# A change to a kernel

A Trainium2 kernel in Tile. Each change is traced through the code before it is run; then its result is given, and at the end why.

## The inputs

From the reference program:

~~~python
D_MODEL = 1024
BATCH = 1
SEQ = 512
DEPTH = 2
GRID_W = 64
CTX_LEN = 256
CONV_WIDTH = 512
CONV_TAPS = 3
HG_WIDTH = 512
HG_HEADS = 4
HG_HEAD_DIM = HG_WIDTH // HG_HEADS
MIX_WIDTH = CONV_WIDTH + HG_WIDTH
PROJ_WIDTH = 3 * CONV_WIDTH + 5 * HG_WIDTH
PROJ_SPLITS = (CONV_WIDTH, 2 * CONV_WIDTH, 3 * CONV_WIDTH, 3 * CONV_WIDTH + HG_WIDTH, 3 * CONV_WIDTH + 2 * HG_WIDTH, 3 * CONV_WIDTH + 3 * HG_WIDTH, 3 * CONV_WIDTH + 4 * HG_WIDTH)
CTX_STATE_LO = 3 * CONV_WIDTH + HG_WIDTH
CTX_STATE_HI = 3 * CONV_WIDTH + 4 * HG_WIDTH
CHUNK = 16
N_GROUPS = 4
EXPERTS_PER_GROUP = 8
N_EXPERTS = N_GROUPS * EXPERTS_PER_GROUP
TOP_K = 2
D_EXPERT = 512
ROUTE_BLOCK = 128
N_MOD = 6
NORM_EPS = 1e-6
kernel_name = 'hybrid_conv_hgrn2_hmoe_dit'
_first_inputs = setup_inputs
_narrow_inputs = setup_inputs
~~~

The reference program's inputs, by name, type and shape:

~~~text
x: float32 [1, 512, 1024]
c: float32 [1, 1024]
ctx: float32 [1, 256, 1024]
c_ctx: float32 [1024]
norm_w: float32 [2, 2, 1024]
w_ada: float32 [2, 1024, 6144]
b_ada: float32 [2, 6144]
w_in: float32 [2, 1024, 4096]
conv_w: float32 [2, 3, 512]
conv_norm_w: float32 [2, 512]
hg_lb: float32 [2, 2, 512]
hg_norm_w: float32 [2, 128]
w_out: float32 [2, 1024, 1024]
w_rg: float32 [2, 1024, 4]
b_rg: float32 [2, 4]
w_re: float32 [2, 1024, 32]
b_re: float32 [2, 32]
w_e_gu: float32 [2, 32, 1024, 1024]
w_e_down: float32 [2, 32, 512, 1024]
final_norm_w: float32 [1024]
~~~

## The kernel

This version passes the check below. Parts that the changes do not touch are left out, as marked.

~~~python
import math
from contextlib import ExitStack
import concourse.bass as bass
import concourse.tile as tile
from concourse import mybir
from concourse.bass import ds
from concourse._compat import with_exitstack
F32 = mybir.dt.float32
F32R = mybir.dt.float32r
I32 = mybir.dt.int32
BF = mybir.dt.bfloat16
AF = mybir.ActivationFunctionType
# ... lines 13 to 16 left out
D = 1024
# ... lines 18 to 26 left out
class Backbone:
    def __init__(self, tc, io, out, dbg=None):
        self.tc, self.nc, self.io, self.out, self.dbg = tc, tc.nc, io, out, dbg or {}
    def setup(self, consts, tmp, ps, dram, stp):
        nc, io = self.nc, self.io
        self.modr = [dram.tile([2, 6 * D], F32, name=f"modr{l}") for l in range(2)]
        self.rows = rows = tmp.tile([128, 128], F32, name="rows")
        nc.gpsimd.memset(rows, 0.0)
        q = nc.sync
        def put(r, src):
            q.dma_start(rows[r:r + src.shape[0], :], src)
# ... lines 38 to 53 left out
        nc.tensor.transpose(pt[:, :128], rows, self.ident)
# ... lines 55 to 91 left out
    def setup_router(self, consts, tmp):
# ... lines 93 to 153 left out
        for l in range(2):
# ... lines 155 to 174 left out
            self.rankb.append(b)
# ... lines 176 to 180 left out
            st["ps"] = ps.tile([128, 512], F32, name="ada", bufs=1)
# ... lines 182 to 194 left out
            nc.tensor.matmul(st["ps"][32 * j:32 * j + 32, :], self.sT[:, k, :], w[:, 512 * j:512 * j + 512],
                             start=k == 0, stop=k == 7)
# ... lines 197 to 199 left out
        nc.vector.tensor_add(row, st["ps"], row)
# ... lines 201 to 217 left out
    def rstd(self, pool, ss, n, width, bufs=2):
# ... lines 219 to 232 left out
    def modulated(self, l, i, H, src, pool):
        nc = self.nc
        s = 0 if i < 4 else 1
        sl = slice(128 * i, 128 * i + 128)
# ... lines 237 to 246 left out
        for h in range(2):
            mh = m[:, 4 * h:4 * h + 4, :]
            if l:
                nc.scalar.copy(H[h][:, :, 0, sl], mh)
# ... lines 251 to 274 left out
    def split_w(self, src, pool, nat=False, eng=None):
# ... lines 276 to 280 left out
        nc.scalar.copy(W[:, 0], w)
# ... lines 282 to 285 left out
    def proj_T(self, W, H, ps, ctx=True):
        nc = self.nc
        for t in ((slice(0, 384), slice(384, 768)) if ctx else (slice(0, 512),)):
# ... lines 289 to 295 left out
    def proj_N(self, W, H, i, ps, group=range(4)):
        nc = self.nc
        pa = ps.tile([128, 512], F32, name="acc", bufs=3)
        t = slice(128 * i, 128 * i + 128)
# ... lines 300 to 320 left out
    def head(self, l, hd, K2, Q2, Dk, q, Vn, SG, pool, hg, ps):
# ... lines 322 to 346 left out
        def merged(b):
            KM = pool.tile([128, TQ], F32, name="tmp", bufs=3)
            nc.scalar.copy(vw(KM[:], 0, [[2 * b, TQ // (2 * b)], [b, 2], [1, b]]), half(Kv, TOK, 0, TQ, b))
# ... lines 350 to 384 left out
        nc.scalar.copy(vw(Av, 0, [[640, 4], [1, 128]]), PA[:, 0, :].rearrange(n3, a=4))
        if not last:
            nc.scalar.copy(vw(Acv, 0, [[384, 2], [1, 128]]), PA[:, 1, :256].rearrange(n3, a=2))
        for r in range(4):
            rr = slice(32 * r, 32 * r + 32)
# ... lines 390 to 400 left out
        nc.scalar.copy(vw(Av, 128, [[1280, 2], [384, 2], [1, 128]]),
                       PA[:, 0, :].rearrange("p (a c b) -> p a c b", a=2, c=2))
        if not last:
            nc.scalar.copy(vw(Acv, 128, [[128, 2], [1, 128]]), PA[:, 1, :256].rearrange(n3, a=2))
# ... lines 405 to 410 left out
        for e in range(2):
            nc.scalar.copy(vw(Av, 1024 * e + 256 * (1 - e), [[512, 2], [1, 256]]), PA[:, e, :].rearrange(n3, a=2))
        hs = slice(128 * hd, 128 * hd + 128)
# ... lines 414 to 419 left out
        nc.scalar.copy(KT, PT)
# ... lines 421 to 426 left out
        nc.scalar.copy(S0, PT[:, :256])
# ... lines 428 to 448 left out
    def conv(self, l, cb, H, YC, CS, wcol, pool, wp, ps):
        nc = self.nc
        last = l == 1
        T = SEQ if last else TOK
        t = YC[:, cb, :T]
        W = self.split_w(wcol(4 + cb), wp)
        for p, r in self.proj_T(W, H, ps, not last):
            nc.scalar.copy(t[:, r], p)
# ... lines 457 to 498 left out
    def mixer(self, l, ps, st, ms):
# ... lines 500 to 502 left out
        T = 128 * nt
# ... lines 504 to 507 left out
        with pool("hy", "right") as hy, pool("wp", "right") as wp, pool("sg", "right") as sgp:
# ... lines 509 to 515 left out
            Vn = vnp.__enter__().tile([128, 6, 512], F32, name="Vn")
# ... lines 517 to 519 left out
            def val(W, i):
                nc.scalar.copy(Vn[:, i, :], self.proj_N(W, H, i, ps))
            with pool("p0", "right") as p0:
# ... lines 523 to 532 left out
                else:
                    W = nat(6, range(2), nc.vector)
                    with tc.manual_schedule(engines={mybir.EngineType.DVE}):
# ... lines 536 to 553 left out
            hg = hgp.__enter__()
            with pool("p1", "right") as p1:
# ... lines 556 to 560 left out
                pa = pap.__enter__()
                def background(n):
                    for _ in range(n):
                        if ada:
                            self.ada_step(*ada.pop(0), ast, pa, ps, nc.scalar, 2)
# ... lines 566 to 606 left out
                pap.__exit__(None, None, None)
                chain(3)
                hgp.__exit__(None, None, None)
                vnp.__exit__(None, None, None)
                if l == 0:
                    self.stp.__exit__(None, None, None)
# ... lines 613 to 626 left out
    def spread(self, t, out, ps):
        nc = self.nc
        n = t.shape[0]
        for h in range(0, n, 4):
# ... lines 631 to 634 left out
            nc.scalar.copy(out[:, 128 * h:128 * h + 512], p)
    def modrow(self, l, s, m):
        return self.modr[l][s:s + 1, m * D:(m + 1) * D]
    def split_c(self, l, YC, Yc):
# ... lines 639 to 641 left out
        for g0 in range(0, nt, n):
            sl = slice(128 * g0, 128 * (g0 + n))
# ... lines 644 to 648 left out
    def split_h(self, l, SG, Yh, ps):
# ... lines 650 to 652 left out
        for g0 in range(0, nt, n):
            sl = slice(128 * g0, 128 * (g0 + n))
# ... lines 655 to 664 left out
    def proj_out(self, l, hy, sgp, SG, YC, CS, p2, wp, ps):
# ... lines 666 to 687 left out
        def bc(s, m, name, c=slice(0, D), bufs=1):
# ... lines 689 to 700 left out
        for g, h in ((0, 0), (0, 1), (1, 0)):
            if h == 1:
                W.append(wo(1, 0))
            elif g == 1:
                W.append(wo(1, 1))
            for s, tiles in streams:
                m2 = bc(s, 2, "m2", slice(512 * h, 512 * h + 512), 2)
                for i in tiles:
                    part(g, h, i, W[0], m2)
            W.pop(0)
        w3 = hy.tile([128, 3, 2, D], F32, name="HA")
        w1 = hy.tile([128, 2, D], F32, name="YC")
        self.pre.append(self.load_chunks(32 * l + self.static[l][1], range(4), [w3[:, 0], w3[:, 1], w3[:, 2], w1]))
        hTs = [wp.tile([128, 8, 128], F32, name="raw", bufs=self.raw_bufs) for _ in range(2)]
        rows = {}
        for s, tiles in streams:
            m2 = bc(s, 2, "m2", slice(512, 1024), 2)
# ... lines 718 to 720 left out
            for i in tiles:
                rows[i] = (m2, ab[:, 0], ab[:, 1])
        def chain(i, rs):
            x = self.X[:, i, :]
            t1 = W3[:, i % 3, :]
            nc.vector.scalar_tensor_tensor(t1, x, rs, rows[i][1], op0=OP.mult, op1=OP.mult)
            nc.vector.tensor_add(t1, t1, rows[i][2])
            nc.sync.dma_start(self.h2[128 * i:128 * i + 128, :], t1)
            hT = hTs[i % 2]
            for hh in range(2):
# ... lines 731 to 734 left out
                nc.scalar.copy(hT[:, 4 * hh:4 * hh + 4, :], pt.rearrange("p (k t) -> p k t", k=4))
# ... lines 736 to 740 left out
            nc.scalar.copy(lt, pl[:, :128])
# ... lines 742 to 746 left out
        for i in range(nt + 2):
            if i < nt:
                part(1, 1, i, W[0], rows[i][0])
# ... lines 750 to 758 left out
        self.pre.append(self.load_chunks(32 * l + self.static[l][2], (0,), [w3[:, 2]]))
    def route(self, l, pool, ps):
# ... lines 761 to 833 left out
        stat = self.static[l]
        ns = len(stat)
        sl = slice(stat[0], stat[0] + ns)
# ... lines 837 to 892 left out
        slot, blk = pf[:, 1], pf[:, 0]
# ... lines 894 to 916 left out
        of = T([1], p=32)
# ... lines 918 to 927 left out
        pg = T([nt])
        nc.vector.reduce_sum(pg, eg.rearrange("p (a b) -> p a b", b=4), axis=AX)
        nc.vector.reciprocal(pg, pg)
# ... lines 931 to 934 left out
        tt(self.G[:, 0, :nt], pg, den, OP.mult)
# ... lines 936 to 964 left out
        rows = T([3, 32])
        nc.vector.tensor_copy(rows, rk[:, 128:224].rearrange("p (v e) -> p v e", v=3))
        base, room, fl = rows[:, 0], rows[:, 1], rows[:, 2]
# ... lines 968 to 970 left out
        w = tt(AP_[:, 0], pos, bt(room), OP.is_ge)
# ... lines 972 to 978 left out
        nc.scalar.copy(self.pf[:, :, :, :nt], pf)
# ... lines 980 to 990 left out
        for n, k, f in self.pairs[l]:
            for h in range(2):
                pr = slice(64 * h, 64 * h + 64)
                s_ = slice(f + h, f + h + 2 * k - 1, 2)
# ... lines 995 to 1004 left out
        for n, k, f in self.pairs[l]:
            for h in range(2):
                pr = slice(64 * h, 64 * h + 64)
                nc.vector.tensor_copy(self.gt128[pr, :, n:n + k], self.gt64[pr, :, f + h:f + h + 2 * k - 1:2])
        yield
    def load_chunks(self, e, which, tiles, q=None):
# ... lines 1011 to 1013 left out
        i = slice(e, e + 1) if isinstance(e, int) else ds(e, 1)
# ... lines 1015 to 1020 left out
    def ring(self, n=6):
        out = []
        for _ in range(n):
            pool, name = self.slots.pop(0)
            self.slots.append((pool, name))
            out.append(pool.tile([128, 2, D], F32, name=name))
# ... lines 1027 to 1029 left out
    def scatter(self, yb, idx, rows):
        nc = self.nc
        st = nc.gpsimd.indirect_dma_start(
            out=rows, out_offset=bass.IndirectOffsetOnAxis(ap=idx, axis=0), in_=yb, in_offset=None,
            bounds_check=rows.shape[0] - 1, oob_is_err=False)
        for o in self.scats:
            self.tc.declare_no_dep(st.ins, o.ins, reason="each row is written by one block")
        self.scats.append(st)
    def gather(self, xb, idx, rows):
        self.nc.gpsimd.indirect_dma_start(
            out=xb, out_offset=None, in_=rows, in_offset=bass.IndirectOffsetOnAxis(ap=idx, axis=0),
            bounds_check=rows.shape[0] - 1, oob_is_err=False)
# ... lines 1042 to 1044 left out
    def rows_in(self, kind, idx, xb, pool, ps):
# ... lines 1046 to 1050 left out
        xT = []
        for a in range(0, w // 128, 4):
# ... lines 1053 to 1056 left out
            t = pool.tile([128, 4, 128], F32, name="xT", bufs=self.xT_bufs)
            nc.vector.tensor_copy(t[:, :n].rearrange("p a b -> p (a b)"), pt[:, :128 * n])
            xT.append(t)
        q = w // 128
        return [xT[(k % q) // 4][:, k % q % 4, kind * (k // q):kind * (k // q) + kind] for k in range(8)]
    def gate_up(self, kind, xT, c, gu, pg):
        nc = self.nc
        f = 128 // kind
        for k in (2 * c, 2 * c + 1):
            st, sp = k == 0, k == 7
            if f == 1:
                for u in range(2):
                    nc.tensor.matmul(pg[u], xT[k], gu[:, k % 2, 512 * u:512 * u + 512], start=st, stop=sp)
            else:
                w = D // f
                for u in range(f):
                    nc.tensor.matmul(pg[kind * u:kind * u + kind, :w], xT[k], gu[:, k % 2, w * u:w * u + w],
                                     start=st, stop=sp)
    def activate(self, kind, pg, pool, ps):
        nc = self.nc
        hT = pool.tile([128, 4, 128], F32, name="hT", bufs=2)
        if kind == 128:
            h = pool.tile([128, 512], F32, name="au", bufs=2)
            nc.scalar.activation(h, pg[0], AF.Sigmoid)
            nc.vector.tensor_mul(h, pg[0], h)
            nc.vector.tensor_mul(h, pg[1], h)
# ... lines 1083 to 1085 left out
            nc.scalar.copy(hT.rearrange("p a b -> p (a b)"), pt)
            return [hT[:, k, :] for k in range(4)]
        f = 128 // kind
        w = D // f
        au = pool.tile([128, 512], F32, name="au", bufs=2)
        nc.scalar.copy(au[:, :w], pg[:, :w])
        pt = ps.tile([128, 512], F32, name="pS", bufs=2)
        for j in range(w // 128):
            nc.tensor.transpose(pt[:, 128 * j:128 * j + 128], self.every_other(au, j), self.ident)
        pv = pt[:, :w].rearrange("p (j u s) -> p j u s", u=2, s=64)
        hT = vw(hT[:], 0, [[64, w // 128], [1, 64]])
        nc.scalar.activation(hT, pv[:, :, 0, :], AF.Sigmoid)
        nc.vector.tensor_mul(hT, pv[:, :, 0, :], hT)
        nc.vector.tensor_mul(hT, pv[:, :, 1, :], hT)
        if f == 2:
            return [hT[:, k, :] for k in range(4)]
        return [hT[:, k % 2, 32 * (k // 2):32 * (k // 2) + 32] for k in range(4)]
    def down(self, kind, hT, dn, idx, pool, ps, last=False):
        nc = self.nc
        f = 128 // kind
        w = D // f
        if len(idx) == 2:
            return self.down_here(kind, hT, dn, idx, pool, ps, last)
        idx, g0, g1 = idx
        def scale(pr, o, c):
            nc.scalar.activation(ms[pr, :o], self.m5s[pr, 1, c], AF.Copy, scale=g1[pr])
            nc.vector.scalar_tensor_tensor(ms[pr, :o], self.m5s[pr, 0, c], g0[pr], ms[pr, :o], op0=OP.mult, op1=OP.add)
        if f == 1:
            for h in range(2):
                c = slice(512 * h, 512 * h + 512)
                ms = pool.tile([128, 512], F32, name="au", bufs=2)
                scale(slice(0, 128), 512, c)
                py = ps.tile([128, 512], F32, name="acc", bufs=3)
                for k in range(4):
                    nc.tensor.matmul(py, hT[k], dn[k // 2][:, k % 2, c], start=k == 0, stop=k == 3)
                yb = pool.tile([128, 512], F32, name="ys", bufs=4)
                nc.vector.tensor_mul(yb, py, ms)
                self.scatter(yb, idx[h], self.yb.rearrange("t (f d) -> (t f) d", f=2))
            return
        ms = pool.tile([128, 512], F32, name="au", bufs=2)
        for u in range(f):
            scale(slice(kind * u, kind * u + kind), w, slice(w * u, w * u + w))
        yb = pool.tile([128, 512], F32, name="ys", bufs=4)
        py = ps.tile([128, 512], F32, name=self.py[0], bufs=self.py[1])
        for k in range(4):
            for u in range(f):
                nc.tensor.matmul(py[kind * u:kind * u + kind, :w], hT[k], dn[k // 2][:, k % 2, w * u:w * u + w],
                                 start=k == 0, stop=k == 3)
        nc.vector.tensor_mul(yb[:, :w], py[:, :w], ms[:, :w])
        self.scatter(yb[:, :w], idx, self.yb.rearrange("t (f d) -> (t f) d", f=f))
    def down_here(self, kind, hT, dn, idx, pool, ps, last):
        nc = self.nc
        tok, gate = idx
        f = 128 // kind
        w = D // f
        grp = self.groups.setdefault(kind, [])
        e = len(grp)
        if not grp:
            self.YB.append(self.YB.pop(0))
            self.into[kind] = self.YB[-1]
        YB = self.into[kind]
        grp.append(tok)
        if len(grp) == f:
            self.tokens(kind, pool)
        if f == 1:
            for h in range(2):
                c = slice(512 * h, 512 * h + 512)
                py = ps.tile([128, 512], F32, name="acc", bufs=3)
                for k in range(4):
                    nc.tensor.matmul(py, hT[k], dn[k // 2][:, k % 2, c], start=k == 0, stop=k == 3)
                nc.vector.scalar_tensor_tensor(YB[:, c], py, gate, self.m5[:, c], op0=OP.mult, op1=OP.mult)
        else:
            py = ps.tile([128, 512], F32, name=self.py[0], bufs=self.py[1])
            part = [(slice(kind * ((e - u) % f), kind * ((e - u) % f) + kind), slice(w * u, w * u + w)) for u in range(f)]
            for k in range(4):
                if k == 2 and last:
                    for _ in range(10):
                        nc.tensor.matmul(ps.tile([128, 512], F32, name="pS", bufs=2), self.onesb,
                                         self.onesb[:, 0:1].to_broadcast([128, 512]), start=True, stop=True)
                for pr, c in part:
                    nc.tensor.matmul(py[pr, :w], hT[k], dn[k // 2][:, k % 2, c], start=k == 0, stop=k == 3)
# ... lines 1167 to 1173 stand in the diff
        grp = self.groups[kind]
        tk = pool.tile([128, 4], F32, name="tk", bufs=2)
        if len(grp) < f:
            nc.vector.memset(tk, 4096.0)
        for g in range(f):
            pr = slice(kind * g, kind * g + kind)
            for u in range(f):
                e = (u + g) % f
                if e < len(grp):
                    nc.vector.tensor_copy(tk[pr, u:u + 1], grp[e][pr])
        for i in range(4):
            for u in range(f):
                nc.vector.tensor_scalar(self.OT[:, u, 128 * i:128 * i + 128], self.io128, 128.0 * i, tk[:, u:u + 1],
                                        op0=OP.add, op1=OP.is_equal)
    def merge(self, kind, ps):
# ... lines 1189 to 1202 stand in the diff
            else:
                t = ps.tile([128, 2, 512], F32, name="pA", bufs=1)
                pa = [t[:, 0, :], t[:, 1, :]]
            for c in range(0, D, n):
                for v in range(2):
                    nc.tensor.matmul(pa[c // 512][:, c % 512:c % 512 + n], self.OT[:, c // w, 128 * i:128 * i + 128],
                                     YR[:, v, c:c + n], start=v == 0, stop=v == 1)
            for h in range(2):
                x = self.X[:, i, 512 * h:512 * h + 512]
                nc.vector.tensor_add(x, pa[h], x)
    def begin(self, w, units, xp, ps):
        xT = self.take_rows(units, xp, ps)
        pg = self.sums(units, ps)
        self.chunks(w, units, xT, pg, range(4))
        return w, units, pg
    def take_rows(self, units, xp, ps):
        return [self.rows_in(kind, ri, self.rows_tile(kind), xp, ps) for kind, ri, wi in units]
    def sums(self, units, ps):
        pg = []
        for j, (kind, ri, wi) in enumerate(units):
            if kind < 128:
                pg.append(ps.tile([128, 512], F32, name="acc", bufs=3))
            elif j == 0:
                p = ps.tile([128, 2, 512], F32, name="pA", bufs=1)
                pg.append([p[:, 0, :], p[:, 1, :]])
            else:
                pg.append([ps.tile([128, 512], F32, name="acc", bufs=3) for _ in range(2)])
        return pg
    def chunks(self, w, units, xT, pg, cs):
        for c in cs:
            for j, u in enumerate(units):
                self.gate_up(u[0], xT[j], c, w[c], pg[j])
    def banks(self, units):
        return sum(1 if u[0] < 128 else 2 * (j > 0) for j, u in enumerate(units))
    def ahead(self, l, units, now):
        if l and (len(units) > 1 or units[0][0] == 128):
            return 0
        n = self.banks(units)
        if n + self.banks(now) <= 3 and units[0][0] + now[0][0] < 256:
            return 2
        return 1 if n < 3 else 0
    def end(self, b, pool, ps, last=False, between=None):
        w, units, pg = b
        act = lambda j: self.activate(units[j][0], pg[j], pool, ps)
        hT = [act(0)]
        for j, (kind, ri, wi) in enumerate(units):
            if j + 1 < len(units):
                hT.append(act(j + 1))
            elif between is not None:
                between()
            self.py = ("ada", 1) if between is not None and j + 1 == len(units) else ("acc", 3)
            self.down(kind, hT[j], w[4:], wi, pool, ps, last)
    def rows_tile(self, kind):
        ts = self.xbs[0 if kind == 128 else 1]
        ts.append(ts.pop(0))
        return ts[-1]
    def units(self, l, r):
        out, f, n, p = [], self.col0[l][r], self.rooms[l][r], self.pair0[l][r]
        while n:
            kind = 128 if n >= 128 else 64 if n >= 64 else 32
            t, c = {128: (self.idx128, p), 64: (self.idx64, f), 32: (self.idx32, f)}[kind]
            g = getattr(self, f"gt{kind}")[:, :, c:c + 1]
            wi = t[:, 1, c:c + 1] if kind < 128 else [t[:, 1 + h, c:c + 1] for h in range(2)]
            wi = (getattr(self, f"tk{kind}")[:, c:c + 1], g[:, 0]) if l else (wi, g[:, 0], g[:, 1])
            out.append((kind, t[:, 0, c:c + 1], wi))
            n, f, p = n - kind, f + kind // 64, p + kind // 128
        return out
    def moe(self, l, stat, xp, mp, ps, ms2):
        tc, nc, io = self.tc, self.nc, self.io
        if l:
            self.m5 = mp.tile([128, D], F32, name="m5")
            self.spread(self.m5r, self.m5, ps)
            for i in range(2):
                self.YB.append(self.X[:, 4 + i, :])
                nc.gpsimd.memset(self.YB[-1], 0.0)
# ... lines 1278 to 1289 stand in the diff
        ws, xT, pg, done = {}, {}, {}, {}
        def load(n):
            if n not in ws:
                r = order[n]
                e = nc.sync.value_load(self.eid[0:1, r:r + 1], min_val=32 * l, max_val=32 * l + 31)
                ws[n] = self.load_expert(e, self.ring())
        def rows(n):
            if n not in xT:
                load(n)
                xT[n] = self.take_rows(units[n], xp, ps)
        def chunks(n, k):
            rows(n)
            if n not in pg:
                pg[n] = self.sums(units[n], ps)
            self.chunks(ws[n], units[n], xT[n], pg[n], range(done.get(n, 0), k))
# ... lines 1305 to 1330 stand in the diff
        NOV = self.NOV
        scats = self.scats
        _, vals = nc.values_load_multi_w_load_instructions(self.nov[0:1, 0:1], min_val=0, max_val=NOV)
        ms2.__exit__(None, None, None)
        with tc.If(vals[0] > 0):
            cm = mp.tile([128, 33], F32, name="cm")
            nc.vector.tensor_scalar(cm[:, :32], self.prefix[:, 1:33], self.pcol[:, :1], None, op0=OP.is_le)
            nc.vector.reduce_sum(cm[:, 32:33], cm[:, :32], axis=AX)
            tp = ps.tile([128, 512], F32, name="pS", bufs=2)
            nc.tensor.transpose(tp[:1, :128], cm[:, 32:33], self.ident)
            ei = mp.tile([1, NOV], I32, name="ei")
            nc.vector.tensor_scalar(ei, tp[:1, :NOV], float(32 * l), None, op0=OP.add)
            tab = [ps.tile([128, 512], F32, name="acc", bufs=3) for _ in range(3)]
            nb = float(self.ncols[l])
            io = self.io128[:, :64].unsqueeze(1).to_broadcast([128, 2, 64])
            for c in range(2):
                for i in range(nt):
                    o = mp.tile([128, 512], F32, name="au", bufs=2)
                    nc.vector.tensor_scalar(o[:, :128].rearrange("p (f b) -> p f b", f=2), io,
                                            self.pf[:, 1, c, i:i + 1], None, op0=OP.is_equal)
                    ob, oT = o[:, 256:256 + NOV], o[:, 384:384 + NOV]
                    nc.vector.tensor_scalar(ob, self.io128[:, :NOV], nb, self.pf[:, 0, c, i:i + 1], op0=OP.add,
                                            op1=OP.is_equal)
                    nc.vector.tensor_scalar(oT, ob, self.val[:, 0, i:i + 1], None, op0=OP.mult)
                    nc.vector.scalar_tensor_tensor(oT, ob, self.val[:, 1, i:i + 1], oT, op0=OP.mult, op1=OP.add)
                    nc.tensor.matmul(tab[0][:, :NOV], o[:, :128], oT, start=c + i == 0, stop=c == 1 and i == nt - 1)
                    nc.vector.tensor_scalar(oT, ob, self.G[:, c, i:i + 1], None, op0=OP.mult)
                    nc.tensor.matmul(tab[2][:, :NOV], o[:, :128], oT, start=c + i == 0, stop=c == 1 and i == nt - 1)
                    if c and not l:
                        nc.tensor.matmul(tab[1][:, :NOV], o[:, :128], ob, start=i == 0, stop=i == nt - 1)
            ti = mp.tile([128, 512], F32, name="au", bufs=2)
            c0, c1, c2, c3 = (ti[:, NOV * v:NOV * v + NOV] for v in range(4))
            if l:
                nc.vector.tensor_scalar(c1, tab[0][:, :NOV], 1024.0, None, op0=OP.add)
                nc.vector.tensor_copy(c2, tab[2][:, :NOV])
                nc.vector.memset(c3, 0.0)
            else:
                nc.vector.tensor_scalar(c3, tab[0][:, :NOV], 512.0 - 1024.0, None, op0=OP.is_ge)
                nc.vector.tensor_mul(c3, tab[2][:, :NOV], c3)
                nc.vector.tensor_sub(c2, tab[2][:, :NOV], c3)
                nc.vector.tensor_copy(c1, tab[1][:, :NOV])
                nc.vector.scalar_tensor_tensor(c1, tab[0][:, :NOV], 2.0, c1, op0=OP.mult, op1=OP.add)
                nc.vector.tensor_scalar(c1, c1, 2.0, self.off[64][:, 1:2], op0=OP.mult, op1=OP.add)
            nc.vector.tensor_scalar(c0, tab[0][:, :NOV], 2.0, self.off[64][:, 0:1], op0=OP.mult, op1=OP.add)
            tp = ps.tile([128, 512], F32, name="pS", bufs=2)
            for c in range(4):
                nc.tensor.transpose(tp[:NOV, 128 * c:128 * c + 128], ti[:, NOV * c:NOV * c + NOV], self.ident)
            tx = (mp.tile([128, 512], F32, name="au", bufs=2) if l else mp.tile([128, 512], F32, name="ys", bufs=4))[:NOV]
            nc.vector.tensor_copy(tx, tp[:NOV, :])
            nc.sync.dma_start(self.xidx, tx)
            ring = self.ring()
            with tc.For_i(0, vals[0], 1) as j:
                e = nc.sync.value_load(ei[0:1, ds(j, 1)], min_val=32 * l, max_val=32 * l + 31)
                w = self.load_expert(e, ring)
                xf = mp.tile([128, 4], F32, name="xf", bufs=1)
                with nc.allow_non_contiguous_dma(reason="one index per partition"):
                    nc.sync.dma_start(xf, self.xidx[ds(j, 1), :].rearrange("a (c p) -> p (a c)", p=128))
                ix = mp.tile([128, 2], I32, name="ix", bufs=1)
                nc.vector.tensor_copy(ix, xf[:, :2])
                self.scats = []
                wi = (xf[:, 1:2], xf[:, 2:3]) if l else (ix[:, 1:2], xf[:, 2:3], xf[:, 3:4])
# ... lines 1392 to 1398 stand in the diff
        y = cp.tile([128, 2, D], F32, name="y", bufs=3)
        rows = self.ybs[l].rearrange("(t j) d -> t (j d)", j=2)[128 * i:128 * i + 128, :]
        n = 1 if i else 2
        for j in range(n):
            nc.sync.dma_start(y.rearrange("p a b -> p (a b)")[:, 2 * D // n * j:2 * D // n * (j + 1)],
                              rows[:, 2 * D // n * j:2 * D // n * (j + 1)])
        x = self.X[:, i, :]
        for j in range(2):
            nc.vector.tensor_add(x, x, y[:, j, :])
    def finish(self):
        tc, nc, io = self.tc, self.nc, self.io
        with tc.tile_pool(name="fin", bufs=1, side="right", reuse_waits="tile") as cp:
            fw = cp.tile([128, D], F32, name="fw")
            nc.sync.dma_start(fw, io["final_norm_w"].rearrange("(a d) -> a d", a=1).to_broadcast([128, D]))
            for i in range(4):
                x = self.X[:, i, :]
                o = cp.tile([128, D], F32, name="o", bufs=4)
                ss = cp.tile([128, 1], F32, name="ss", bufs=2)
                nc.scalar.activation(o, x, AF.Square, accum_out=ss)
                r = self.rstd(cp, ss, 1, D)
                nc.vector.scalar_tensor_tensor(o, x, r[:, :1], fw, op0=OP.mult, op1=OP.mult)
                nc.sync.dma_start(self.out[0, 128 * i:128 * i + 128, :], o)
    def pool(self, name, l, side):
        return self.tc.tile_pool(name=f"{name}{l}", bufs=1, side=side, reuse_waits="tile")
    def dbgout(self, l, **k):
        for n, t in k.items():
            if f"{n}{l}" in self.dbg:
                a = t[:]
                if a.dtype == F32R:
                    a = a.bitcast(F32)
                self.nc.sync.dma_start(self.dbg[f"{n}{l}"], a)
    rooms = [[320, 192, 128, 96, 96, 96] + [64] * 10 + [32] * 13 + [0] * 3,
             [160, 96, 96, 96] + [64] * 8 + [32] * 17 + [0] * 3]
    static = [[7, 8, 9], [7, 8, 9]]
    order = [[6, 16, 7, 17, 0, 18, 19, 1, 20, 21, 2, 22, 8, 3, 23, 9, 4, 24, 10, 5, 25, 11, 12, 26, 13, 14, 27, 15, 28],
             [4, 12, 5, 13, 0, 14, 15, 1, 16, 6, 17, 2, 18, 7, 19, 3, 20, 8, 21, 9, 22, 10, 23, 11, 24, 25, 26, 27, 28]]
    NOV = 28
    def plan(self):
        self.col0, self.pair0, self.ncols, self.split, self.pairs = [], [], [], [], []
        for rooms in self.rooms:
            f = p = 0
            col0, pair0, pairs, c64, c32 = [], [], [], [], []
            for n in rooms:
                col0.append(f)
                pair0.append(p)
                if n >= 128:
                    pairs.append((p, n // 128, f))
                c64 += range(f, f + n // 64)
                if n % 64:
                    c32.append(f + n // 64)
                f, p = f + -(-n // 64), p + n // 128
            self.col0.append(col0)
            self.pair0.append(pair0)
            self.ncols.append(f)
            self.split.append((max(c64) + 1, min(c32)))
            self.pairs.append(pairs)
    def run(self, stop=99):
        tc, nc = self.tc, self.nc
        self.plan()
        with ExitStack() as st:
            consts = st.enter_context(tc.tile_pool(name="consts", bufs=1, side="left"))
            ps = st.enter_context(tc.tile_pool(name="ps", bufs=1, space=PSUM))
            dram = st.enter_context(tc.tile_pool(name="dram", bufs=1, space=DRAM))
            self.modc = [[consts.tile([128, 8, 2], F32, name=f"mc{l}{m}") for m in range(2)] for l in range(2)]
            self.modA = [consts.tile([128, 8, 2], F32, name=f"mA{l}") for l in range(2)]
            self.stp = tc.tile_pool(name="st", bufs=1, side="left", reuse_waits="tile")
            stp = self.stp.__enter__()
            with tc.tile_pool(name="tmp", bufs=1, side="right", reuse_waits="tile") as tmp:
                self.setup(consts, tmp, ps, dram, stp)
            self.h2 = dram.tile([TOK, D], F32, name="h2")
            self.xidx = dram.tile([self.NOV, 512], F32, name="xidx")
            self.ybs = [dram.tile([256 * 6, D], F32, name="yb"), None]
            for l in range(2):
                with ExitStack() as ms:
                    self.mixer(l, ps, st, ms)
                    if stop == 4 * l:
                        return
                    with ExitStack() as rs:
                        r = []
                        for i, n in enumerate((3, 3, 2, 3)):
                            p = rs.enter_context(self.pool(f"r{i}", l, "right"))
                            r.append([(p, f"w{j}") for j in range(n)])
                        ms2 = tc.manual_schedule(engines={mybir.EngineType.SP})
                        ms2.__enter__()
                        r0, r1, r2, r3 = r
                        ra = self.slots
                        with self.pool("mx", l, "right") as xp:
                            self.scats = []
                            self.yb = self.ybs[l]
                            if l:
                                self.m5r = xp.tile([8, 128], F32, name="m5r")
                                nc.scalar.dma_start(self.m5r, self.modrow(l, 0, 5).rearrange("a (r j) -> (a r) j", j=128))
                            self.xT_bufs = 3 if l else 4
                            ns, nb = len(self.static[l]), self.ncols[l]
                            for n, k in (("64", nb), ("32", nb), ("128", 8), ("s", ns)):
                                setattr(self, "gt" + n, xp.tile([128, 2 - l, k], F32, name="gt" + n))
                                if l:
                                    setattr(self, "tk" + n, xp.tile([128, k], F32, name="tk" + n))
                            self.xbs = [[], [xp.tile([128, 512], F32, name=f"xb{i}") for i in range(3)]]
                            for t in self.xbs[1]:
                                nc.gpsimd.memset(t, 0.0)
                            with self.pool("rt", l, "right") as rp, self.pool("xq", l, "right") as xq:
                                e, chunk = 32 * l + self.static[l][2], [128, 2, D]
                                xw = xp.tile(chunk, F32, name="xw")
                                self.slots = list(r3)
                                if l:
                                    wl = self.ring(1) + [xq.tile(chunk, F32, name="xq"), self.X[:, 4:6, :], xw] + self.ring(1)
                                else:
                                    wl = self.ring(1) + [xq.tile(chunk, F32, name="xq"), xw] + self.ring(2)
                                late = 5
                                self.pre[2] += self.load_chunks(e, range(1, late), wl[:late - 1])
                                if l:
                                    self.slots = r3[2:] + ra[:4] + r1 + r2 + r0[2:] + r3[:1] + ra[4:] + r0[:2] + r3[1:2]
                                else:
                                    self.slots = ra[:4] + r1 + r2 + r0[2:] + r3[:1] + ra[4:] + r0[:2] + r3[1:]
                                rt = self.route(l, rp, ps)
                                next(rt)
                                stat = []
                                for j, w in enumerate(self.pre):
                                    c = slice(j, j + 1)
                                    g = self.gts[:, :, c]
                                    wi = (self.tks[:, c], g[:, 0]) if l else (self.idxs[:, 1, c], g[:, 0], g[:, 1])
                                    stat.append(self.begin(w, [(32, self.idxs[:, 0, c], wi)], xp, ps))
                                    if j == 1:
                                        self.pre[2] += self.load_chunks(e, range(late, 6), wl[late - 1:], nc.gpsimd)
                                if l == 0:
                                    pool, name = self.slots.pop(0)
                                    self.m5s = pool.tile([128, 2, D], F32, name=name)
                                    for s in range(2):
                                        nc.sync.dma_start(self.m5s[:, s], self.modrow(l, s, 5).to_broadcast([128, D]))
                                xw = xp.tile(chunk, F32, name="xw")
                                nc.gpsimd.memset(xw, 0.0)
                                self.xbs[0], self.YB = ([xw[:, 0]], [xw[:, 1]]) if l else ([xw[:, 0], xw[:, 1]], [])
                                next(rt)
                            self.dbgout(l, L=self.L, G=self.G, eid=self.eid, nov=self.nov)
                            if stop == 4 * l + 1:
                                return
                            with self.pool("moe", l, "right") as mp:
                                self.moe(l, stat, xp, mp, ps, ms2)
                if stop == 4 * l + 2:
                    return
            self.finish()
@with_exitstack
def kernel_body(ctx, tc, io, out):
    Backbone(tc, io, out).run()
_INS = ["x", "c", "ctx", "c_ctx", "norm_w", "w_ada", "b_ada", "w_in", "conv_w", "conv_norm_w", "hg_lb", "hg_norm_w",
        "w_out", "w_rg", "b_rg", "w_re", "b_re", "w_e_gu", "w_e_down", "final_norm_w"]
def kernel(**inputs):
    import numpy as _np
    import concourse.bacc as _bacc
    import concourse.tile as _tile
    from concourse import mybir as _mybir
    from concourse.bass_utils import run_bass_kernel_spmd as _run
    nc = _bacc.Bacc("TRN2", target_bir_lowering=False, num_devices=1, dynamic_dma_scratch_size=8192)
    arrays, io = {}, {}
    for name in _INS:
        a = _np.ascontiguousarray(inputs[name])
        arrays[f"in_{name}"] = a
        io[name] = nc.dram_tensor(f"in_{name}", a.shape, _mybir.dt.from_np(a.dtype), kind="ExternalInput").ap()
    out = nc.dram_tensor("out", (1, SEQ, D), F32, kind="ExternalOutput").ap()
    with _tile.TileContext(nc) as tc:
        kernel_body(tc, io, out)
    r = _run(nc, [arrays], core_ids=[0])
    return r.results[0]["out"]
~~~

## The check

Each version is built for the chip and then run in the instruction-level simulator with its race detector on. The run must end, and the outputs must be finite and agree with the reference within bounds. A version can fail by a data race, a semaphore race, a deadlock, NaN or inf, wrong values, a read of memory that it has not written, or a refusal by the build. The simulator fills memory that was never written with NaN and refuses most reads of bytes that still belong to an earlier tile. Tile gives a tile its slot at its first write; tiles of one tag take their slots in the order in which the code first writes them, while other ready work may be reordered; a deadlock over slots is found when the kernel is built.

## Change 1, to the kernel above

~~~diff
--- before.py
+++ after.py
@@ -1167,7 +1167,20 @@
             for pr, c in part:
                 nc.vector.scalar_tensor_tensor(YB[pr, c], py[pr, :w], gate[pr], self.m5[pr, c], op0=OP.mult, op1=OP.mult)
         if len(grp) == f:
-            self.merge(kind, ps)
+            self.complete(kind, ps)
+    def complete(self, kind, ps):
+        nc = self.nc
+        self.merges(ps)
+        YB, YR = self.into[kind], self.YR
+        del self.groups[kind]
+        for h in range(2):
+            c = slice(512 * h, 512 * h + 512)
+            nc.scalar.copy(YR[:, 0, c], YB[:, c])
+            nc.gpsimd.tensor_sub(YR[:, 1, c], YB[:, c], YR[:, 0, c].bitcast(F32))
+        self.full.append(kind)
+    def merges(self, ps):
+        while self.full:
+            self.merge(self.full.pop(0), ps)
     def tokens(self, kind, pool):
         nc = self.nc
         f = 128 // kind
@@ -1189,14 +1202,8 @@
         nc = self.nc
         f = 128 // kind
         w = D // f
-        YB = self.into[kind]
-        del self.groups[kind]
         n = min(w, 512)
         YR = self.YR
-        for h in range(2):
-            c = slice(512 * h, 512 * h + 512)
-            nc.scalar.copy(YR[:, 0, c], YB[:, c])
-            nc.gpsimd.tensor_sub(YR[:, 1, c], YB[:, c], YR[:, 0, c].bitcast(F32))
         for i in range(4):
             if i % 2:
                 pa = [ps.tile([128, 512], F32, name="acc", bufs=3) for _ in range(2)]
@@ -1278,12 +1285,13 @@
             self.OT = mp.tile([128, 4, 512], F32R, name="OT")
             self.YR = mp.tile([128, 2, D], F32R, name="YR")
             self.groups, self.into = {}, {}
+        self.full = []
         left = [u[0] for r in self.order[l] for u in self.units(l, r)]
         def flush():
             for kind in list(self.groups):
                 if kind not in left:
                     self.tokens(kind, mp)
-                    self.merge(kind, ps)
+                    self.complete(kind, ps)
         order = self.order[l]
         N = len(order)
         units = [self.units(l, r) for r in order]
@@ -1305,26 +1313,35 @@
             done[n] = k
         for b in stat[:-1]:
             self.end(b, mp, ps)
+        mpe = tc.manual_schedule(engines={mybir.EngineType.PE})
+        mpe.__enter__()
         for n in range(-1, N):
             now = units[n] if n >= 0 else stat[-1][1]
             k = self.ahead(l, units[n + 1], now) if n + 1 < N - 1 else 0
             if n >= 0:
                 rows(n)
+                if len(now) > 1:
+                    self.merges(ps)
+                chunks(n, 3)
             if k:
                 rows(n + 1)
             if n >= 0:
                 chunks(n, 4)
-            cur = (ws[n], units[n], pg[n]) if n >= 0 else stat[-1]
+            self.merges(ps)
             if k == 2:
                 chunks(n + 1, 1)
-            self.end(cur, mp, ps, n == N - 1, (lambda: chunks(n + 1, k)) if k else None)
+            self.end((ws[n], units[n], pg[n]) if n >= 0 else stat[-1], mp, ps, n == N - 1,
+                     (lambda: chunks(n + 1, k)) if k else None)
             if l and n >= 0:
                 for u in units[n]:
                     left.remove(u[0])
                 flush()
             if n + 1 == N - 1:
+                self.merges(ps)
+                mpe.__exit__(None, None, None)
                 load(n + 1)
                 self.overflow(l, xp, mp, ps, ms2)
+        self.merges(ps)
     def overflow(self, l, xp, mp, ps, ms2):
         tc, nc = self.tc, self.nc
         nt = 4 if l else 6
@@ -1392,7 +1409,8 @@
                 self.end(self.begin(w, [(64, ix[:, 0:1], wi)], xp, ps), mp, ps)
                 if l:
                     self.tokens(64, mp)
-                    self.merge(64, ps)
+                    self.complete(64, ps)
+                    self.merges(ps)
         self.scats = scats
     def combine(self, l, i, cp):
         nc = self.nc
~~~

### Trace

1. Hunks in order.
 a. `down_here`: `merge` becomes `complete`. It runs pending merges, copies `into[kind]` to `YR` (ACT and Pool), and appends to `self.full`. `merges` drains that list.
 b. `merge` loses the copy. It keeps PSUM tags `acc` and `pA`, and reads `OT` and `YR`.
 c. `moe`: `self.full = []`; `flush` calls `complete`.
 d. Loop: `tc.manual_schedule(engines={mybir.EngineType.PE})` is entered before `for n` and left before `overflow`. `chunks(n, 3)` comes before `rows(n + 1)`, and `merges` come at three places. The tags under PE order are `xT`, `pS`, `acc`, `pA`, `ada`, `hT`, `au` and the weight ring.
 e. `overflow`: `complete` then `merges`.

2. Names. `self.full` is set in `moe` before the first `end`. `YR` and `OT` are allocated for l = 1, and `down_here` is reached only there, since l = 0 has three-element `wi`. In `complete`, `nc.scalar.copy` and `nc.gpsimd.tensor_sub` have SBUF operands only, as before, so GpSimd touches no PSUM. Closed by `YB, YR = self.into[kind], self.YR`.

3. Can `tokens` overwrite `OT` before a deferred merge has read it? `tokens` runs in `down_here` before `complete`, so two completions within one `end` would be wrong. Count for l = 1:
 - stat gives 32s 1, 2, 3; n=0 (rank 4) gives 64 first; n=1 (rank 12) gives the fourth 32, complete.
 - n=2 (rank 5): 64 complete. n=4 (rank 0: 128, 32): 128 complete, 32 only second of its group (rank 13 was first). n=6 (rank 15): 32 complete.
 - n=7 (64, 32): both first. n=9: 64 complete. n=11 (64, 32): 64 first, 32 fourth, so one completion.
 - n=13: 64; n=15 (64, 32): first and third; n=16: 32; n=17: 64; n=21: 64.
 - n=23 (rank 11): 64 first, and `flush` completes it with `full` empty. n=24: 32. n=25 to 28: the last 32 group.
 No `end` completes two kinds, and `self.merges(ps)` stands before every `end` in the loop. Before the loop, the two stat ends complete nothing. `OT` is safe, and `YR` is guarded by the first call in `complete`.

4. PSUM during a merge: a merge takes `pA` and two `acc`. For single-unit n, `pg[n]` holds one `acc`, so the total is three of `bufs=3`. For l = 1 with several units (128 first would hold `pA`), `if len(now) > 1: self.merges(ps)` runs before `chunks(n, 3)` makes `pg`, and `ahead` returned 0 for such a successor. `chunks(n + 1, 1)` follows the merge. No cycle there.

5. Start of l = 1: the stat groups write `YB[0]`, which is the new `xw[:, 1]`. Its memset waits for the old `xw`, which is `wl[3]`, chunk 4 of the last stat expert. Therefore the two first `py` tiles hold two `acc` until the last stat `down`. With k = 2, `chunks(0, 1)` comes first on PE and needs the third `acc`, held by `pg` of the last stat unit. That is freed by `nc.scalar.copy(au[:, :w], pg[:, :w])`, an ACT instruction needing no later PE work. Then `down` writes `ada` and frees `xw`. This closes.

6. Weight ring: could `chunks(n+1, 1)` wait on a slot freed by `down(n)` behind it on PE? `ring()` takes 6. The slots visible are r0 to r3 (3, 3, 2, 3 = 11) plus `ra`, less one for `m5s` in l = 0. Chunk 0 or 1 of n+1 then reuses a slot last used by an expert before n, whose `down` stands earlier on PE. Closed by the list given to `self.slots`.

7. `xT`, the tag with `bufs=self.xT_bufs`. How many tiles does one `rows(n)` write? In `rows_in`, `for a in range(0, w // 128, 4)` makes one tile per four blocks. The lines that set w are left out, but the return fixes it: `q = w // 128` and the slice `kind * (k // q)` must reach 128 columns for k = 7, so q is 8 for kind 128, 4 for 64, 2 for 32. That is two tiles for kind 128 and one for the others.

 l = 1, `xT_bufs = 3`: the largest expert is 160 = 128 + 32, three tiles. It fits. `rows(n + 1)` after `chunks(n, 3)` gets the 128 unit's first tile, whose last reader is k = 3 (c = 1), already earlier on PE. Fine.

 l = 0, `self.xT_bufs = 3 if l else 4` gives 4. `rooms[0][0]` is 320, so `units(0, 0)` yields kinds 128, 128, 64. That is 2 + 2 + 1 = 5 tiles.

8. Follow rank 0 in l = 0. `order[0]` is 6, 16, 7, 17, 0, ..., so rank 0 is n = 4. At n = 3, `banks(units[4])` is 0 + 2 + 1 = 3, and with rank 17 the sum is 4, so the first test fails and `return 1 if n < 3 else 0` gives 0. So all of `rows(4)` is written at n = 4, before `chunks(4, 3)`.
 - xT tiles A, B (unit 0), C, D (unit 1) take all four slots once earlier experts' matmuls finish.
 - Unit 2's transposes into `pS` can run. Then `nc.vector.tensor_copy(t[:, :n]...)` is the first write of tile E and needs a slot.
 - The earliest release is tile A, read at k = 0..3, because for q = 8 `(k % q) // 4` is 0 there. Its last reader is unit 0 at c = 1 (k = 2, 3). Tile C likewise ends at c = 1, B and D at c = 3.

9. PE order in `chunks`: `for c in cs: for j, u in enumerate(units): self.gate_up(...)`. For c = 0 that is unit 0 (k = 0, 1), unit 1 (k = 0, 1), unit 2 (k = 0, 1), and only then c = 1, unit 0. Unit 2 at k = 0 reads tile E. E waits for A or C; each waits for a c = 1 matmul; those stand behind unit 2's c = 0 matmul on PE.

 Without the manual schedule, c = 1 of units 0 and 1 was ready work and could pass unit 2's c = 0. The `pg` banks do not hinder that: `pA`, two `acc` and one `acc` fit. With `manual_schedule` on PE the written order holds, as its name and the reshuffled loop indicate, and the cycle closes: tensor_copy E → release of A → matmul c=1 unit 0 → matmul c=0 unit 2 → tensor_copy E.

10. Can anything else release a slot? Only matmuls read xT tiles, and the previous expert's tiles are already counted as free. `chunks(4, 3)` starts at `done.get(4, 0)` = 0, since k was 0 at n = 3. Nothing breaks the cycle.

11. Rest, briefly. Rank 1 of l = 0 (192 = 128 + 64) needs 3 tiles, so it fits. In `overflow`, PE is no longer manual, `full` is empty on entry, and `complete` plus `merges` keeps the old order within the loop body.

12. Weighing. The deferred merges keep `OT`, `YR` and PSUM consistent (steps 3 and 4). The `xT` cycle at n = 4 of l = 0 lies on every schedule that keeps PE in code order. It is a wait over tile slots, so it should show when the kernel is built, before any value is computed. The one reservation is that the implementation of `manual_schedule` is not printed. The forecast is a deadlock.

Verdict before the run: it deadlocks (chance of passing: 8 in 100).

### Result

The version deadlocked.

~~~text
DeadlockException: Deadlock detected!
Tile xT_5995 (needed by I-5996, InstTensorCopy from kernel.py::1058) is waiting for a slot of tag 'xT' (without tag= or offset=, a tile's tag is its name) of pool 'mx0' (bufs=4); all of that tag's slots are held by xT_5961, xT_5968, xT_5978, xT_5985.
Tile w2_6220 (needed by I-6226, InstDMACopy from kernel.py::1017) is waiting for a slot of tag 'w2' (without tag= or offset=, a tile's tag is its name) of pool 'r00' (bufs=1); all of that tag's slots are held by w2_5941.
If the tiles on a line above must be live at the same time, raise bufs= for their tag or give some of them another tag.
  line 1577, in kernel: with _tile.TileContext(nc) as tc:
~~~

## Trying a fix

Steps 7 to 10 found this fault. In the first tile line, xT_5995 is the fifth tile of rank 0, and xT_5961, xT_5968, xT_5978 and xT_5985 are its first four, which fill bufs=4 of pool mx0. The w2_6220 line is likely the load queue stuck behind it. A repair must put a releasing c = 1 matmul before unit 2.

~~~diff
--- before.py
+++ after.py
@@ -1237,6 +1237,6 @@
         return pg
     def chunks(self, w, units, xT, pg, cs):
-        for c in cs:
-            for j, u in enumerate(units):
+        for j, u in enumerate(units):
+            for c in cs:
                 self.gate_up(u[0], xT[j], c, w[c], pg[j])
     def banks(self, units):
~~~

In chunks(4, 3), unit 0 now runs c = 0 to 2 before unit 2 starts, so its first xT tile is released and the fifth gets a slot. The tile of rows(5) can take unit 1's first. Each unit has its own PSUM tiles and keeps its k order, and no memory is added. Unit 0 now needs w[2] sooner, whose slot should come from an older expert. Main risk: another cycle under manual PE order, hidden so far, in the omitted slot lists or in layer 1. Chance of passing: 77 in 100.

The patched version passed the check.

The run confirms that unit-by-unit order in `chunks` removes the circular wait, and shows no other cycle; the patched version was not run on a chip. The patch cures the fault for the check and adds no memory. In `chunks(4, 3)` it gives up the interleaving by weight chunk: unit 1's first matmul now stands behind unit 0's on `w[2]`. "A repair must put a releasing c = 1 matmul before unit 2" is too strong: by the code a fifth slot would also break this wait, though that was not run. That the `w2_6220` line follows from the load queue was a guess at left-out lines.

## Why change 1 failed

A tile that waits for a slot gets it only if the slot's last reader can run before the waiting tile's own readers. Where both run on one engine whose order is fixed, the slot's last reader has to stand before them in the code. The rule follows from the slot rules in the check and the order that `tc.manual_schedule(engines={mybir.EngineType.PE})` keeps. Before the change PE was free in this loop, so the ready c = 1 matmuls of the first two units could pass the third unit's c = 0.

On a chip. The build stops while the instructions are being ordered, so no program exists and nothing reaches a chip.

The trace in hindsight. The forecast of a deadlock was right, by the real cause. Steps 7 to 9 decided it, and they hold: the tile count against four slots, then the order in `chunks`.

Step 9 assumed what `manual_schedule` does, as step 12 admitted. The deadlock, and the pass once only the order of the two loops in `chunks` was exchanged, support that reading. Step 7 inferred w from the return line of `rows_in`, and the message bears the count out. Step 6 leaned on `ra`, whose contents are left out. The failing run could not test the deferred merges of steps 3 to 5; the patched version passes with those lines unchanged.

To carry over. When a change fixes an engine's order with `manual_schedule`, count for the largest unit list the tiles of each tag written before that engine's first release. If the count exceeds `bufs`, check whether the release stands behind a reader of the waiting tile; here five `xT` tiles met four slots.
